# A change to a kernel

A Trainium2 kernel in raw Bass. Each change is traced through the code before it is run; then its result is given, and at the end why.

## The inputs

From the reference program:

~~~python
D_MODEL = 1024
BATCH = 1
SEQ = 1024
DEPTH = 1
N_MIXERS = 2
EPS = 1e-6
ATT_Q_HEADS = 16
ATT_KV_HEADS = 4
ATT_GROUP = ATT_Q_HEADS // ATT_KV_HEADS
ATT_HEAD_DIM = 64
WINDOW = 128
ATT_BLOCK = 128
REL_BUCKETS = 32
REL_MAX_DIST = 128
RET_HEADS = 4
RET_QK_DIM = D_MODEL // RET_HEADS
RET_V_DIM = 2 * RET_QK_DIM
RET_CHUNK = 128
ROPE_BASE = 10000.0
FFN_HIDDEN = -(-8 * D_MODEL // (3 * 256)) * 256
CHUNK = 64
N_MOD = 6
M_HEADS = 4
M_QK_DIM = 128
M_V_DIM = 256
M_QK_WIDTH = M_HEADS * M_QK_DIM
M_V_WIDTH = M_HEADS * M_V_DIM
CONV_WIDTH = 4
A_HEADS = 8
Q_LORA = 384
KV_LORA = 256
QK_NOPE = 128
QK_ROPE = 64
V_HEAD = 128
A_V_WIDTH = A_HEADS * V_HEAD
ROPE_THETA = 10000.0
Q_BLOCK = 128
N_BRANCHES = 2
IN_SIZES = (M_QK_WIDTH, M_QK_WIDTH, M_V_WIDTH, M_V_WIDTH, M_HEADS, M_HEADS,
            Q_LORA, KV_LORA, QK_ROPE, N_BRANCHES * D_MODEL)
D_IN = sum(IN_SIZES)
IN_SPLIT_POINTS = tuple(sum(IN_SIZES[:i + 1]) for i in range(len(IN_SIZES) - 1))
N_GROUPS = 4
def setup_inputs(seed=0):
    out = dict(first_inputs(seed))
    for name, value in second_inputs(seed + 1).items():
        if name != "x":
            out[name + "_2"] = value
    return out
def setup_inputs(seed=0):
    import zlib
    import numpy as np
    out = dict(_drawn_inputs(seed))
    spreads = {}
    factors = {'att_sink': 64.0,
     'mix_norm_pre': 3.931,
     'mix_norm_post': 2.864,
     'ffn_norm_pre': 2.675,
     'ffn_norm_post': 3.423,
     'mod_b_2': 3.458,
     'norm1_g_2': 8.0,
     'conv_b_2': 8.0,
     'igate_b_2': 64.0,
     'fgate_b_2': 7.545,
     'q_norm_g_2': 8.0,
     'kv_norm_g_2': 8.0,
     'w_uq_2': 3.751,
     'norm2_g_2': 5.39,
     'b_group_2': 7.762,
     'b_router_2': 8.0,
     'final_norm_g_2': 7.517}
    for name, (base, spread) in spreads.items():
        noise = np.random.default_rng([zlib.crc32(name.encode()), seed]).standard_normal(out[name].shape)
        drawn = base * np.exp(spread * noise) if base else spread * noise
        out[name] = __import__('jax').numpy.asarray(drawn.astype(out[name].dtype))
    for name, factor in factors.items():
        out[name] = (out[name] * factor).astype(out[name].dtype)
    return out
~~~

## The kernel

This version passes the check below. Parts that the changes do not touch are left out, as marked.

~~~python
from contextlib import ExitStack
import numpy as np
import concourse.bass as bass
from concourse import mybir
F32 = mybir.dt.float32
F32R = mybir.dt.float32r
I32 = mybir.dt.int32
U32 = mybir.dt.uint32
ACT = mybir.ActivationFunctionType
ALU = mybir.AluOpType
AX = mybir.AxisListType
P = 128
D = 1024
KD = D // P
S = 1024
# ... lines 16 to 19 left out
KF = FFN // P
# ... lines 21 to 23 left out
A_AT = X_AT + 32 * KIB
B_AT = A_AT + 64 * KIB
# ... lines 26 to 30 left out
class Chip:
    def __init__(self, nc, ctx):
        self.nc, self.sems = nc, []
        self.psum = ctx.enter_context(nc.psum_tensor("psum", [P, 8, HALF], F32))
        at = C_AT
        self.ones = self.place("ones", [P, P], F32, at)
        self.ident = self.place("ident", [P, P], F32, at + 512)
# ... lines 38 to 41 left out
        self.eps = self.place("eps", [P, 1], F32, at + 2176)
        self.x = self.place("x_res", [P, KD, S], F32, X_AT)
    def place(self, name, shape, dt, at):
        return self.nc.alloc_sbuf_tensor_at(name, shape, dt, offset=at)
    def sem(self, name):
# ... lines 47 to 52 stand in the diff
        self.nc.all_engine_barrier()
    def weights(self, name, kw, raw_at=None):
        at = W_AT if raw_at else W_AT + 8 * kw
        raw = self.place(name + "_w_raw", [P, 2, kw], F32, raw_at or W_AT)
        hi = self.place(name + "_w_hi", [P, 2, kw], F32R, at)
        lo = self.place(name + "_w_lo", [P, 2, kw], F32R, at + 8 * kw)
        return raw, hi, lo
    def weights_in_turns(self, name, kw, raw_at):
        raw = self.place(name + "_w_raw", [P, 2, kw], F32, raw_at)
        both = self.place(name + "_w_split", [P, 2, 2, kw], F32R, W_AT)
        return raw, both[:, :, 0, :], both[:, :, 1, :]
class FirstWeights:
    def __init__(self, chip, name, w_dram, kw, hi, lo, raw=None):
        self.chip, self.w_dram, self.hi, self.lo = chip, w_dram, hi, lo
        self.raw = chip.place(name + "_first_raw", [P, kw], F32, FREE_AT + 5 * KIB)[:] if raw is None else raw
# ... lines 68 to 79 left out
class NextProduct:
    EARLY = 6
    def __init__(self, chip, name, w_dram, w, halves, early=EARLY):
        self.early = early
        self.nc, self.w_dram, self.halves = chip.nc, w_dram, halves
        self.raw, self.hi, self.lo = (t[:, 0, :] for t in w)
        self.arrived, self.hi_made, self.lo_made = (chip.sem(f"{name}_next_{x}") for x in ("arrived", "hi_made", "lo_made"))
    def on_sp(self, sp):
        sp.dma_start(self.raw, self.w_dram[0, :, :]).then_inc(self.arrived, 16)
    def on_act(self, act):
        self.halves.round(range(0, 1))
        act.wait_ge(self.arrived, 16)
        self.nc.scalar.copy(self.hi, self.raw).then_inc(self.hi_made, 1)
        self.halves.round(range(1, self.early))
    def on_pool(self, pool):
        pool.wait_ge(self.hi_made, 1)
        self.nc.gpsimd.tensor_tensor(self.lo, self.raw, self.hi.bitcast(F32), ALU.subtract).then_inc(self.lo_made, 1)
    def on_dve(self, dve):
        self.halves.subtract(dve, range(0, self.early))
class LaterModulation:
    TILES, SPLIT = 8, 5
    def __init__(self, chip, name, w_dram, cond_at, mod_at, places, cols=384, slots=1):
        self.chip, self.w_dram, self.cond_at, self.mod_at, self.COLS, self.slots = chip, w_dram, cond_at, mod_at, cols, slots
# ... lines 103 to 110 left out
    def on_sp(self, sp, j, u):
# ... lines 112 to 125 left out
    def on_dve(self, dve, j, u):
# ... lines 127 to 145 left out
    def turn(self, pe, t, slot):
        pe.wait_ge(self.summed, KD * t + KD + KD * self.slots)
        n = self.COLS // P
        for m in range(n):
            mm = pe.matmul(self.chip.psum[:, 4, ds(n * t + m)], self.acc[slot][:, m * P:(m + 1) * P], self.chip.ones[:, 0:1],
# ... lines 151 to 167 left out
def rstd_steps(chip, name, width, n, bank, summed, out):
# ... lines 169 to 171 left out
    def on_dve(dve):
# ... lines 173 to 175 left out
    def on_act(act):
        act.wait_ge(summed, 1)
        nc.scalar.activation(out[:], sums, ACT.Sqrt, scale=1.0 / width, bias=chip.eps[:, 0:1]).then_inc(root, 1)
    return on_dve, on_act
def norm_modulate(chip, name, xs, n_k, n, load_x=None, update=None, gain=None, scale_col=None, shift_col=None,
# ... lines 181 to 192 left out
    if update:
        y, y_acc, *y_gate = update
# ... lines 195 to 197 left out
    def full(k):
        return whole[:, k, :] if whole is not None else ring[k % 4][:]
# ... lines 200 to 206 left out
    def free_ring(engine, k):
        if whole is None and k >= 4:
            engine.wait_ge(q["hi"], k - 3)
            engine.wait_ge(q["lo"], k - 3)
    with nc.Block() as block:
        @block.sync
        def _(sp):
            if beside:
                beside[0](sp)
            if load_x is not None:
                for u in range(4):
                    sp.dma_start(xs[:, 2 * u:2 * u + 2, :], load_x[:, 2 * u:2 * u + 2, :]).then_inc(x_in[u], 16)
            if store_x is not None:
# ... lines 220 to 222 left out
        def _(pe):
            if update:
                for h in range(nh):
                    mm = nc.tensor.matmul(chip.psum[:, 2 + h, :], chip.ones[:], y_acc[:, h * HALF:(h + 1) * HALF], start=True, stop=True)
                mm.then_inc(y_summed, 1)
            if gain is None:
# ... lines 229 to 231 left out
            for i in range(pairs):
# ... lines 233 to 236 left out
                for h in range(nh):
                    mm = nc.tensor.matmul(chip.psum[:, h, :], chip.ones[:], ring[2 * i % 4][:, h * HALF:(h + 1) * HALF],
# ... lines 239 to 241 left out
        def _(act):
            if update:
                act1(act)
            if gain is None:
                return
            for k in range(n_k):
                if load_x is not None:
                    act.wait_ge(x_in[k // 2], 16)
                if update:
# ... lines 251 to 257 left out
            for k in range(n_k):
                if k % 2 == 0:
                    act.wait_ge(q["t"], k + 1)
                    free_ring(act, k)
                    if scale_col is not None:
# ... lines 263 to 266 left out
                if whole is None:
# ... lines 268 to 270 left out
        def _(dve):
            if gain is not None:
                if scale_col is not None:
# ... lines 274 to 278 left out
            if update:
# ... lines 280 to 295 left out
            if gain is None:
# ... lines 297 to 305 left out
            for k in range(n_k + 2):
                if k < n_k:
# ... lines 308 to 311 left out
                    if k % 2 == 1:
                        dve.wait_ge(q["t"], n_t)
                        free_ring(dve, k)
                        if scale_col is not None:
                            nc.vector.tensor_scalar(full(k), tt[k % 4][:], coef[:, k:k + 1],
                                                    chip.mod[:, shift_col + k:shift_col + k + 1], ALU.mult, ALU.add).then_inc(q["full_d"], 1)
                        else:
# ... lines 319 to 327 stand in the diff
    n_kc = n_k // chunks
    w_raw, w_hi, w_lo = w or chip.weights(name, n_kc * P, raw_at)
    ready = 1 if w else 0
    w_in = [chip.sem(f"{name}_w_in0"), second_in or chip.sem(f"{name}_w_in1")]
    hi_made, lo_made, used = chip.sem(name + "_w_hi_made"), chip.sem(name + "_w_lo_made"), chip.sem(name + "_used")
    first_lo = chip.sem(name + "_first_lo")
    per = 2 * chunks
    two_early = halves is not None and halves.splits
    own_first = two_early and halves.pair
    second_early = halves is not None and halves.between is not None
# ... lines 338 to 340 left out
    tail = chunks * (n_m - 2 * (n_pairs - 1))
    def pairs(engine, body, unroll=False):
        if unroll:
# ... lines 344 to 349 left out
    def tiles(engine, j, steps, work):
        for u in range(steps // chunks):
            work(engine, j, u, sums(u), used, chunks * (2 * j + u + 1) + 2)
    with nc.Block() as block:
        @block.sync
        def _(sp):
# ... lines 356 to 363 left out
            def body(j, is_last, steps):
                for v in range(steps):
                    load(per * j + v, v % 2)
                    if on_sp and v % chunks == chunks - 1:
                        on_sp(sp, j, v // chunks)
            def loaded_body():
                for v in range(2 if second_in else 1, per):
                    load(v, v % 2)
                    if on_sp and v // chunks == 1 and v % chunks == 0:
                        on_sp(sp, 0, 0)
            def body_behind_loaded():
                for v in range(per):
                    load(per + v, v % 2)
                    if on_sp and v == 0:
                        on_sp(sp, 0, 1)
                    if second_sp and v % chunks == chunks - 1:
                        second_sp(sp, v // chunks)
                    if on_sp and v % chunks == chunks - 1:
                        on_sp(sp, 1, v // chunks)
# ... lines 383 to 392 left out
            if following:
                sp.wait_ge(hi_made, per * (n_pairs - 1) + tail + 1)
                sp.wait_ge(lo_made, per * (n_pairs - 1) + tail + 1)
                following.on_sp(sp)
# ... lines 397 to 399 left out
        def _(act):
            def split(slot, s, arrived):
                act.wait_ge(w_in[slot], arrived)
                act.wait_ge(used, s + 1)
                if second_free and isinstance(s, int) and s == 1:
                    second_free(act)
                nc.scalar.copy(w_hi[:, slot, :], w_raw[:, slot, :]).then_inc(hi_made, 1)
            if halves and halves.splits:
                halves.on_act(act, lambda slot=0: split(slot, slot, 16))
            else:
                if not ready:
                    split(0, 0, 16)
                if halves:
                    halves.on_act(act, (lambda: split(1, 1, 16)) if second_early else None)
            if "act" in start:
                start["act"](act)
            def body(j, is_last, steps):
                for v in range(steps):
                    if not (is_last and v == steps - 1) and not ((two_early or second_early) and isinstance(j, int) and j == 0 and v == 0):
                        split((v + 1) % 2, per * j + v + 1, 16 * (chunks * j + (v + 1) // 2 + 1))
                    if on_act and v % chunks == chunks - 1:
                        u = v // chunks
                        on_act(act, j, u, sums(u), used, chunks * (2 * j + u + 1) + 2)
            if second_early and not unroll:
# ... lines 424 to 427 left out
            else:
                pairs(act, body, unroll)
# ... lines 430 to 435 left out
        def _(pool):
            if "pool" in start:
                start["pool"](pool)
            def body(j, is_last, steps, first=False):
                for v in range(steps):
                    if first and v == 0:
# ... lines 442 to 446 left out
                    parts = 4 if chunks > 1 else 1
                    width = n_kc * P // parts
                    for part in range(parts):
                        cols = slice(part * width, (part + 1) * width)
                        last = nc.gpsimd.tensor_tensor(w_lo[:, v % 2, cols], w_raw[:, v % 2, cols], w_hi[:, v % 2, cols].bitcast(F32),
                                                       ALU.subtract)
                    last.then_inc(lo_made, 1)
                    if on_pool and v % chunks == chunks - 1:
                        u = v // chunks
                        on_pool(pool, j, u, sums(u), used, chunks * (2 * j + u + 1) + 2)
            body(0, False, per, first=True)
# ... lines 458 to 460 left out
            if following:
                following.on_pool(pool)
# ... lines 463 to 465 left out
        def _(dve):
# ... lines 467 to 469 left out
            if halves and halves.splits:
                halves.on_dve(dve, split_first)
            else:
                if not ready:
                    split_first()
                if halves:
                    halves.on_dve(dve)
            if "dve" in start:
                start["dve"](dve)
            if on_dve:
                pairs(dve, lambda j, is_last, steps: tiles(dve, j, steps, on_dve), unroll)
# ... lines 481 to 484 left out
                end["dve"](dve)
        @block.tensor
        def _(pe):
            pe.sem_inc(used, 2)
            pe.sem_inc(hi_made, 2 + ready)
# ... lines 490 to 495 stand in the diff
                    pe.wait_ge(lo_made, per * j + v + 3)
                    if c == 0:
                        banks_read(pe, j, u)
                    for k in range(n_kc):
                        for p3, (w, a) in enumerate(((w_hi, hi), (w_hi, lo), (w_lo, hi))):
                            if first:
                                halves.on_pe(pe, u, c * n_kc + k, p3)
                            for h in range(nh):
                                mm = nc.tensor.matmul(chip.psum[:, 2 * u + h, :], w[:, v % 2, k * P:(k + 1) * P],
                                                      (a[u] if isinstance(a, tuple) else a)[:, c * n_kc + k, h * HALF:(h + 1) * HALF],
                                                      start=(c == 0 and k == 0 and p3 == 0),
                                                      stop=(c == chunks - 1 and k == n_kc - 1 and p3 == 2))
                    mm.then_inc(used, 1)
                    if on_pe and c == chunks - 1:
# ... lines 510 to 514 left out
            elif halves and unroll and chunks > 1:
                for j in range(n_pairs):
                    body(j, j == n_pairs - 1, tail if j == n_pairs - 1 else per, first=j == 0)
            elif halves:
                body(0, False, per, first=True)
                with pe.Fori(1, n_pairs - 1) as j:
                    body(j, False, per)
                body(n_pairs - 1, True, tail)
            else:
# ... lines 524 to 533 stand in the diff
    squared, added, copied, coef_made = (chip.sem(f"{name}_{x}") for x in ("squared", "added", "copied", "coef_made"))
    x_in = chip.sem(name + "_x_in")
    def start_sp(sp):
        if beside:
            beside.start_sp(sp)
    def start_pe(pe):
# ... lines 540 to 551 left out
    y_ring = [chip.place(f"{name}_y{u}", [P, n], F32, FREE_AT + (7 + 4 * u) * KIB) for u in range(2)] if spill is not None else None
    y_sent = [chip.sem(f"{name}_y_sent{u}") for u in range(2)]
    def end_act(act):
        if spill is not None:
            for u in range(2):
                act.wait_ge(y_sent[u], 16 * KD // 2)
    def on_pe(pe, j, u):
        if beside:
            beside.on_pe(pe, j, u)
        if other:
            other.on_pe(pe, 2 * j + u)
    def end_sp(sp):
        if load_x is not None:
            sp.dma_start(chip.x[:], load_x).then_inc(x_in, 16)
            sp.wait_ge(x_in, 16)
    def on_act(act, j, u, sums, used, done):
        if gate_col is not None and u == 0 and not (isinstance(j, int) and j > 0):
            act.wait_ge(coef_made, 1)
        if following and 2 * j + u == KD - 1:
            act.wait_ge(used, done - 1)
            following.on_act(act)
# ... lines 573 to 575 left out
        if gate_col is None:
            nc.scalar.copy(tile_of(y, 2 * j + u), sums).then_inc(copied, 1)
        elif spill is None:
            nc.scalar.activation(tile_of(y, 2 * j + u), sums, ACT.Identity, scale=coef[:, ds(2 * j + u)]).then_inc(copied, 1)
        else:
# ... lines 581 to 584 left out
            act.dma_start(spill[2 * j + u, :, :], y_ring[u][:]).then_inc(y_sent[u], 16)
        if other:
            other.on_act(act, 2 * j + u)
    def start_dve(dve):
        if gate_col is not None:
# ... lines 590 to 592 left out
    def on_dve(dve, j, u, sums, used, done):
        if beside:
            beside.on_dve(nc.vector, j, u)
        if following and 2 * j + u == KD - 1:
            following.on_dve(dve)
        dve.wait_ge(squared, 2 * j + u + 1)
        dve.wait_ge(added, 2 * j + u + 1)
        nc.vector.tensor_tensor(acc[:], acc[:], sq[1 - u][:], ALU.add).then_inc(added, 1)
        if other:
            other.on_dve(dve, 2 * j + u)
    gemm(chip, name, w_dram, KD, n_k, hi, lo, n, lambda pe, j, u: pe.wait_ge(copied, 2 * j + u + 1),
# ... lines 604 to 610 stand in the diff
    G_LAST_AT = X_AT + 28 * KIB
    FIRST_ORDER = ("gate_a", "gate_b")
    ORDER = ("sum2", "sum1", "sum3", "sum4", "up_b")
    def __init__(self, chip, w_dram, w_out_dram, w_out, y, y_acc, x_dram, g_dram, m2_dram, s0_dram):
        self.chip, self.nc, self.w_dram, self.y, self.y_acc, self.x_dram = chip, chip.nc, w_dram, y, y_acc, x_dram
# ... lines 616 to 646 left out
        self.w_out = w_out
        self.out_raw = place("fi_out_raw", [P, KF // 2 * P], F32, A_AT + 56 * KIB)
        self.w_out_dram = w_out_dram
# ... lines 650 to 678 left out
    def on_sp(self, sp, early):
# ... lines 680 to 710 left out
        sp.dma_start(self.out_raw[:], self.w_out_dram[0, :, :]).then_inc(q["out_in"], 16)
# ... lines 712 to 729 left out
    def on_pe(self, pe):
        q, chip, mm_ = self.q, self.chip, self.nc.tensor.matmul
# ... lines 732 to 750 left out
        for half in range(2):
            mm_(chip.psum[:, 1 + half, :], chip.ones[:], self.y_acc[:, half * HALF:(half + 1) * HALF], start=True, stop=True)\
                .then_inc(q["y_summed"], 1)
        for k in range(KD):
            pe.wait_ge(q["squared"], k + 1)
            mm_(chip.psum[:, 3, :], chip.ones[:], self.sq[k % 2][:], start=(k == 0), stop=(k == KD - 1)).then_inc(q["used"], 1)
        for j in range(0, KF, 2):
            if j == 6:
                pe.wait_ge(q["added"], KD - 1)
                mm_(chip.psum[:, 5, :], chip.ones[:], self.sq_sum[:], start=True, stop=True).then_inc(q["summed1"], 1)
# ... lines 761 to 789 left out
    def on_act(self, act, early):
        q, nc, chip = self.q, self.nc, self.chip
# ... lines 792 to 898 left out
        for j in range(KF):
# ... lines 900 to 912 left out
            if j == 2:
                act.wait_ge(q["out_in"], 16)
                nc.scalar.copy(self.w_out[1][:, 0, :], self.out_raw[:]).then_inc(q["out_hi"], 1)
    def on_dve(self, dve, early):
        q, v, chip = self.q, self.nc.vector, self.chip
# ... lines 918 to 931 left out
        def update(k, half):
# ... lines 933 to 989 left out
        for k in range(KD):
            update(k, 0)
# ... lines 992 to 1010 left out
        for n in range(2 * KF):
# ... lines 1012 to 1019 left out
            elif n <= 10:
                if n <= 8:
                    update(n - 1, 1)
# ... lines 1023 to 1041 left out
        for j in range(KF):
# ... lines 1043 to 1093 left out
            if j == 2:
                dve.wait_ge(q["out_hi"], 1)
                v.tensor_tensor(self.w_out[2][:, 0, :], self.out_raw[:], self.w_out[1][:, 0, :].bitcast(F32), ALU.subtract)\
# ... lines 1097 to 1102 left out
    def run(self, early, second_in):
        q = self.q
        with self.nc.Block() as block:
            @block.sync
            def _(sp):
                store = self.on_sp(sp, early)
# ... lines 1109 to 1111 left out
                sp.dma_start(self.w_out[0][:, 1, :], self.w_out_dram[1, :, :]).then_inc(second_in, 16)
# ... lines 1113 to 1118 left out
            def _(act):
                self.on_act(act, early)
            @block.vector
            def _(dve):
                self.on_dve(dve, early)
class LoadTiles:
    def __init__(self, tiles, free, until):
        self.tiles, self.free, self.until = tiles, free, until
    def on_act(self, act, m):
        if 1 <= m <= len(self.tiles.tiles):
            self.tiles.load(act, lambda: act.wait_ge(self.free, self.until), (m - 1,))
    def on_dve(self, dve, m):
        pass
    def on_pe(self, pe, m):
        pass
class UpdateAndNorm:
    def __init__(self, chip, acc, y_dram, gain, scale_col, shift_col, x_dram):
        self.chip, self.acc, self.y_dram, self.gain, self.scale_col, self.shift_col, self.x_dram = \
# ... lines 1137 to 1149 left out
    def load_rows(self, sp, part):
# ... lines 1151 to 1153 left out
    def on_act(self, act, m):
# ... lines 1155 to 1171 left out
    def on_dve(self, dve, m):
# ... lines 1173 to 1208 left out
    def on_pe(self, pe, m):
        if m == 0:
            self.chip.nc.tensor.matmul(self.chip.psum[:, 5, :], self.chip.ones[:], self.acc[:], start=True, stop=True)\
                .then_inc(self.y_summed, 1)
        elif m == 5:
            pe.wait_ge(self.added, 7)
            self.chip.nc.tensor.matmul(self.chip.psum[:, 5, :], self.chip.ones[:], self.sum[:], start=True, stop=True)\
                .then_inc(self.summed, 1)
class LastNorm:
# ... lines 1218 to 1222 left out
        self.chip, self.y, self.y_acc, self.gain, self.scale_col, self.shift_col = chip, y, y_acc, gain, scale_col, shift_col
# ... lines 1224 to 1238 left out
    def first_pair(self, pe, w_hi, w_lo, hi, lo, w_lo_made, used):
        chip, mm_ = self.chip, self.chip.nc.tensor.matmul
        def products(u, k, h, start, stop, waits=None):
            for p3, (w, a) in enumerate(((w_hi, hi), (w_hi, lo), (w_lo, hi))):
                if waits is not None and p3 < 2:
# ... lines 1244 to 1254 left out
        mm_(chip.psum[:, 4, :], chip.ones[:], self.y_acc[:], start=True, stop=True).then_inc(self.y_summed, 1)
        early(range(0, 2))
        for k in range(KD):
            pe.wait_ge(self.squared, k + 1)
            mm_(chip.psum[:, 5, :], chip.ones[:], self.sq[k % 4][:], start=(k == 0), stop=(k == KD - 1)).then_inc(self.used, 1)
# ... lines 1260 to 1264 left out
    def on_act(self, act, split):
        chip = self.chip
# ... lines 1267 to 1294 left out
    def on_dve(self, dve, split_first):
        chip, v = self.chip, self.chip.nc.vector
# ... lines 1297 to 1331 left out
SECOND_EARLY = 8
def ffn(chip, w_in_dram, w_out_dram, mod_w_dram, att_y, att_acc, y_dram, x_dram, g_dram, m2_dram, s0_dram):
    w_out = chip.weights_in_turns("ffo", KF // 2 * P, A_AT + 16 * KIB)
# ... lines 1335 to 1337 left out
    gate_up = Sevenths(chip, w_in_dram, w_out_dram, w_out, att_y, att_acc, x_dram, g_dram, m2_dram, s0_dram)
    first = TileHalves(chip, "ff0g", g_dram[0], gate_up.g_sent[0],
                       ((range(0, 3), A_AT + 56 * KIB), (range(3, 7), A_AT), (range(7, 11), A_AT + 8 * KIB), (range(11, 15), X_AT + 16 * KIB),
                        (range(15, 19), A_AT), (range(19, 21), X_AT + 24 * KIB)),
                       g[0][:, :, 0, :], g[0][:, :, 1, :], first=Sevenths.EARLY, between=11,
                       last=(gate_up.g_last, gate_up.q["g0_made"], KF))
    second_in = chip.sem("ff0o_second_in")
    gate_up.run(first, second_in)
    second = TileHalves(chip, "ff1g", g_dram[1], gate_up.g_sent[1],
                        ((range(0, 6), X_AT), (range(6, 11), X_AT + 12 * KIB), (range(11, 16), X_AT + 22 * KIB), (range(16, 22), A_AT)),
                        g[1][:, :, 0, :], g[1][:, :, 1, :], first=SECOND_EARLY, between=SECOND_EARLY + 3)
    def later(half):
        return LaterModulation(chip, f"ff{half}m", mod_w_dram[8 * half:8 * half + 8, :, :], KD, (6 + 3 * half) * KD,
# ... lines 1351 to 1363 stand in the diff
BAND = 3 * P
BIG = -8.0e30
def token_major(chip, pe, a_hi, a_lo, w_hi, w_lo, n_k, width, before, summed, bank=0):
    nc = chip.nc
    for n in range(NB):
# ... lines 1369 to 1384 left out
        self.hi_made, self.lo_made = chip.sem("ba_hi_made"), chip.sem("ba_lo_made")
# ... lines 1386 to 1396 left out
def opening(chip, A, h_hi, h_lo, v, bias, bias_table_dram, weights):
# ... lines 1398 to 1429 left out
    with nc.Block() as block:
# ... lines 1431 to 1464 left out
        def _(pool):
            nc.gpsimd.memset(chip.ones[:], 1.0).then_inc(q["made"], 1)
            nc.gpsimd.memset(chip.eps[:], EPS).then_inc(q["made"], 1)
            nc.gpsimd.memset(chip.ident[:], 0.0).then_inc(q["zeroed"], 1)
            pool.wait_ge(q["zeroed"], 1)
            nc.gpsimd.affine_select(out=chip.ident[:], in_=chip.ident[:], compare_op=ALU.not_equal,
# ... lines 1471 to 1474 left out
        def _(pe):
            pe.wait_ge(q["made"], 3)
            for i in range(KD // 2):
                pe.wait_ge(q["paired"], i + 1)
                for n in range(2):
                    mm = nc.tensor.matmul(chip.psum[:, n, :], chip.ones[:], half(ring[2 * i % 4], n),
# ... lines 1481 to 1499 left out
            for n in range(2):
                mm = nc.tensor.matmul(chip.psum[0:1, n, :], chip.ones[:, 0:1], half(acc[:], n), start=False, stop=True)
            mm.then_inc(q["sh_rows"], 1)
            pe.wait_ge(q["sc_row"], 1)
            for m in range(KD):
                mm = nc.tensor.matmul(chip.psum[:, 5, SC + m:SC + m + 1], sc_row[0:1, m * P:(m + 1) * P], chip.ones[0:1, 0:1],
# ... lines 1506 to 1508 left out
            for m in range(KD):
                mm = nc.tensor.matmul(chip.psum[:, 6, SH + m:SH + m + 1], sh_row[0:1, m * P:(m + 1) * P], chip.ones[0:1, 0:1],
# ... lines 1511 to 1615 left out
def band_attention(chip, weights, sink_dram, h_hi, h_lo, bias, v, y, ahead):
# ... lines 1617 to 1654 left out
    with nc.Block() as block:
# ... lines 1656 to 1755 left out
        def _(pe):
# ... lines 1757 to 1779 left out
            def turn(j):
                nk = band(unit(j)[2])[1]
                for i in range(2):
# ... lines 1783 to 1786 left out
                    for c in range(nk):
                        mm = nc.tensor.transpose(chip.psum[:, TURN + i, c * P:(c + 1) * P],
                                                 pr[u % 6][:, 1 + c * P:1 + (c + 1) * P], chip.ident[:])
# ... lines 1790 to 1813 left out
class Halves:
    splits = False
    def __init__(self, chip, name, y, hi, lo, n_k, slot=0, first=0, between=None):
        self.between = between
        self.nc, self.y, self.hi, self.lo, self.n_k, self.slot, self.first = chip.nc, y, hi, lo, n_k, slot, first
        self.hi_made, self.lo_made = chip.sem(name + "_hi_made"), chip.sem(name + "_lo_made")
# ... lines 1820 to 1827 left out
    def on_act(self, act, second=None):
        if second:
            self.round(range(self.first, self.between))
            second()
            self.round(range(self.between, self.n_k))
        else:
            self.round(range(self.first, self.n_k))
    def on_dve(self, dve):
        self.subtract(dve, range(self.first, self.n_k))
# ... lines 1837 to 1839 left out
class LateHalves(Halves):
    def __init__(self, chip, name, y, hi, lo, n_k, steps, y_made, slot):
        super().__init__(chip, name, y, hi, lo, n_k, slot, between=5)
        self.steps, self.y_made = steps, y_made
    def on_act(self, act, second=None):
        for k in range(self.n_k):
            if k == self.between:
                second()
                act.wait_ge(self.y_made, 4 * XH + 1)
            self.nc.scalar.copy(self.hi[:, k, :], self.y[:, k, :]).then_inc(self.hi_made, 1)
    def on_dve(self, dve):
        for step in self.steps:
            step(dve, XH - 1, 1)
        super().on_dve(dve)
class TileHalves(Halves):
    def __init__(self, chip, name, g_dram, sent, groups, hi, lo, first, between, last=None):
        self.last = last
        super().__init__(chip, name, None, hi, lo, KF, first=first, between=between)
# ... lines 1858 to 1862 left out
    def raw(self, k):
        if self.last and k == KF - 1:
            return self.last[0][:]
# ... lines 1866 to 1874 left out
    def round(self, ks):
        for k in ks:
            if self.last and k == KF - 1:
                self.nc.scalar.wait_ge(self.last[1], self.last[2])
# ... lines 1879 to 1889 left out
def latents(chip, A, h_hi, h_lo, lat, ckv_hi, ckv_lo, key_hi, key_lo, table, sums, weights, halves, kept):
    nc = chip.nc
    KEY, GATES, CQ = KV_K, KV_K + 1, KV_K + 2
    raw_at = B_AT + 40 * KIB
# ... lines 1894 to 1909 left out
    def on_act(act, j, u, sums, used, done):
# ... lines 1911 to 1925 left out
    def on_dve(dve, j, u, sums, used, done):
# ... lines 1927 to 1958 left out
    def on_pe(pe, j, u):
        m = 2 * j + u
        if m == KEY:
            pe.wait_ge(q["paired"], 1)
            for h in range(2):
                mm = nc.tensor.matmul(chip.psum[:, 4 + h, :], chip.ones[:], sq[0][:, h * HALF:(h + 1) * HALF], start=True, stop=True)
# ... lines 1965 to 1970 left out
    gemm(chip, "lat", A["w_lat"], N_LAT, KD, h_hi, h_lo, S, lambda pe, j, u: pe.wait_ge(q["copied"], 2 * j + u + 1),
         on_act=on_act, on_dve=on_dve, on_pe=on_pe, start={"act": start_act},
         raw_at=raw_at, halves=halves, unroll=True)
class KeptRemainder:
# ... lines 1975 to 1978 left out
    def load(self, sp, first, end):
        sp.dma_start(self.tile[:, first:end, :].bitcast(F32), self.dram[:, first:end, :]).then_inc(self.back, 16)
# ... lines 1981 to 1990 left out
        self.w_in, self.hi_made, self.lo_made, self.vw_in, self.vw_hi = \
# ... lines 1992 to 2010 left out
        self.chip, self.w_dram, self.table_dram, self.kept = chip, w_dram, table_dram, kept
# ... lines 2012 to 2022 left out
        self.w_in, self.w_hi, self.w_lo, self.table_in, self.projected, self.made, self.hi_made, self.lo_made = \
# ... lines 2024 to 2089 left out
def latent_attention(chip, weights, queries, cq_raw, cq_sums, cq, ckv, key, y, ahead):
    nc = chip.nc
    WQ, WK = weights.WQ, weights.WK
    w_hi, w_lo, hi_made, lo_made = weights.hi, weights.lo, weights.hi_made, weights.lo_made
# ... lines 2094 to 2131 left out
    with nc.Block() as block:
# ... lines 2133 to 2289 left out
        def _(pe):
# ... lines 2291 to 2323 left out
            def turn(t):
# ... lines 2325 to 2329 left out
                for c in range(t % NB + 1):
                    mm = nc.tensor.transpose(chip.psum[:, TURN + c // 4, (c % 4) * P:(c % 4 + 1) * P],
                                             pr[t % 3][:, c * P:(c + 1) * P], chip.ident[:])
# ... lines 2333 to 2344 left out
            for i in range(2 * NB):
# ... lines 2346 to 2354 left out
                if i == 1:
                    for part in range(2):
                        for n in range(2):
                            mm = nc.tensor.matmul(chip.psum[:, 4 + n, :], chip.ones[:], cq_sums[part][:, n * HALF:(n + 1) * HALF],
# ... lines 2359 to 2385 left out
class GateRows:
    ONE, LI, F, T, B, G, M = range(7)
    def __init__(self, chip, gates, bias_dram, rows_dram, g_cols, first):
        self.chip, self.gates, self.bias_dram, self.rows_dram, self.g_cols = chip, gates, bias_dram, rows_dram, g_cols
        self.first = first
# ... lines 2391 to 2399 left out
    def on_act(self, act, j, u):
# ... lines 2401 to 2419 left out
        elif (j, u) == (7, 0):
            act.wait_ge(self.stored, 48)
            act.dma_start(self.g_blocks[:], self.rows_dram[2, :, :].rearrange("h (n p) -> (h n) p", p=P)).then_inc(self.g_in, 16)
            self.first.on_act(act)
    def on_dve(self, dve, j, u):
# ... lines 2425 to 2443 left out
        elif (j, u) == (7, 0):
            self.first.on_dve(dve)
    def end_sp(self, sp):
        sp.wait_ge(self.stored, 48)
        self.first.on_sp(sp)
    def end_pe(self, pe):
        n = XH * NB
        pe.wait_ge(self.g_in, 16)
        pe.transpose(self.chip.psum[:, 7, 0:n], self.g_blocks[:], self.chip.ident[0:n, 0:n]).then_inc(self.g_turned, 1)
# ... lines 2453 to 2455 left out
class FirstHeadWeights:
# ... lines 2457 to 2463 left out
    def on_sp(self, sp):
        for m in range(2):
            sp.dma_start(self.raw[:, m, :], self.w_dram[m, :, :]).then_inc(self.arrived[m], 16)
    def on_act(self, act):
# ... lines 2468 to 2470 left out
    def on_dve(self, dve):
# ... lines 2472 to 2474 left out
def mlstm(chip, first, part_stored, w_dram, wv_dram, conv_dram, rows_dram, g_cols, h_hi, h_lo, y, sums_dram, ahead):
# ... lines 2476 to 2480 left out
    raw, w_hi, w_lo = first.raw, first.hi, first.lo
# ... lines 2482 to 2494 left out
    later = chip.place("ml_later", [P, P], F32, FREE_AT + 17 * KIB)
# ... lines 2496 to 2508 left out
    def span(c, j):
        first = max(c * HALF, j * P)
        return first - c * HALF, (c + 1) * HALF - first
# ... lines 2512 to 2547 left out
    with nc.Block() as block:
# ... lines 2549 to 2551 left out
            sp.sem_inc(s_["lo_made"], 3)
# ... lines 2553 to 2580 left out
        def _(pool):
            nc.gpsimd.memset(zero[:], 0.0).then_inc(s_["zero_made"], 1)
            nc.gpsimd.memset(later[:], 0.0).then_inc(s_["later_made"], 1)
            pool.wait_ge(s_["later_made"], 1)
            nc.gpsimd.affine_select(out=later[:], in_=later[:], compare_op=ALU.is_ge, fill=1.0e30,
# ... lines 2586 to 2597 left out
            def body(h, more):
# ... lines 2599 to 2605 left out
                nc.gpsimd.tensor_tensor(m_cut[:].rearrange("p (n t) -> p n t", n=NB), m_row[:].rearrange("p (n t) -> p n t", n=NB),
                                        later[:].rearrange("p (o t) -> p o t", o=1).broadcast_to([P, NB, P]),
# ... lines 2608 to 2704 left out
        def _(pe):
            with pe.Fori(0, XH) as h:
# ... lines 2707 to 2728 left out
                for u in range(NU + 1):
# ... lines 2730 to 2736 left out
                    if u >= 1:
# ... lines 2738 to 2745 left out
                        if j == 4 * c + 3:
                            pe.wait_ge(s_["added"], NU * h + x + 1)
                            nc.tensor.matmul(chip.psum[:, 2 + 3 * c + XV, :], chip.ones[:], wsum[:, c, :],
                                             start=True, stop=True).then_inc(s_["totalled"], 1)
    return steps, s_["y_made"]
def merge(chip, name, w_dram, h, branch, out, part_dram, last, halves, beside=None, w=None, following=None):
# ... lines 2752 to 2756 left out
    def on_act(act, j, u, sums, used, done):
        if u == 0:
            act.wait_ge(used, done)
            act.wait_ge(mixed, j + 1)
            if last:
                act.wait_ge(added, j + 1)
            nc.scalar.activation(th[:], sums, ACT.Tanh, scale=0.5).then_inc(th_made, 1)
            if last:
                act.dma_start(part[:], part_dram[ds(j), :, :].rearrange("m p t -> p (m t)")).then_inc(part_in, 16)
            if following and isinstance(j, int) and j == KD - 1:
                following.on_act(act)
        elif not last:
            act.wait_ge(mixed, j + 2)
            act.dma_start(part_dram[ds(j), :, :].rearrange("m p t -> p (m t)"), mix[:, 0, :]).then_inc(stored, 16)
        if beside:
            beside.on_act(act, j, u)
    def on_dve(dve, j, u, sums, used, done):
        if u == 0 and following and isinstance(j, int) and j == KD - 1:
            following.on_dve(dve)
        if u == 1:
            dve.wait_ge(used, done)
            dve.wait_ge(th_made, j + 2)
            if last:
# ... lines 2780 to 2783 left out
            if last:
# ... lines 2785 to 2787 left out
        if beside:
            beside.on_dve(dve, j, u)
# ... lines 2790 to 2801 left out
    def start_sp(sp):
        if last:
# ... lines 2804 to 2806 left out
        if not last:
            sp.sem_inc(stored, 16)
    def end_sp(sp):
        if beside:
            beside.end_sp(sp)
# ... lines 2812 to 2818 stand in the diff
    coef = chip.place("go_coef", [P, KD], F32, FREE_AT)
    acc = chip.place("go_acc", [P, S], F32, FREE_AT + 4 * KIB)
    sq = [chip.place(f"go_sq{u}", [P, S], F32, FREE_AT + (8 + 4 * u) * KIB) for u in range(2)]
    halved, added, squared, summed = (chip.sem("go_" + x) for x in ("halved", "added", "squared", "summed"))
    x_in = [chip.sem(f"go_x_in{u}") for u in range(2)]
    def start_sp(sp):
# ... lines 2825 to 2828 left out
    def on_sp(sp, j, u):
# ... lines 2830 to 2835 left out
    def on_act(act, j, u, sums, used, done):
# ... lines 2837 to 2844 left out
    def on_dve(dve, j, u, sums, used, done):
        dve.wait_ge(used, done)
        dve.wait_ge(x_in[u], 16 * j + 32)
        nc.vector.scalar_tensor_tensor(tile_of(chip.x, 2 * j + u), sums, coef[:, ds(2 * j + u)], tile_of(chip.x, 2 * j + u),
                                       ALU.mult, ALU.add).then_inc(added, 1)
        dve.wait_ge(squared, 2 * j + u + 1)
# ... lines 2851 to 2857 stand in the diff
N_MORE = (TOPK * S - NE) // P
N_BLK = NE + N_MORE
N_OUT = G + NE
FAR = 1000.0
def norm_route(chip, gain, scale_col, shift_col, wr_dram, br_dram, h, h_tm_dram, x_tm, slot_w, more_rows, token_ids,
               xg, raw, squares, gate_col, gate_r, weights, in_blk, of_blk, go_on):
# ... lines 2864 to 2881 left out
    both = chip.place("ro_both", [P, TOPK, NB, NE], F32, FREE_AT + 9 * KIB)
# ... lines 2883 to 2910 left out
    with nc.Block() as block:
# ... lines 2912 to 2953 left out
        def _(pe):
            def turn(t):
# ... lines 2956 to 2958 left out
                for k in range(KD):
                    mm = nc.tensor.transpose(chip.psum[:, 4 + 2 * (t % 2) + k // 4, (k % 4) * P:(k % 4 + 1) * P],
                                             src[:, k, i * P:(i + 1) * P], chip.ident[:])
                mm.then_inc(q["turned"], 1)
            for n in range(2):
                nc.tensor.matmul(chip.psum[:, n, :], chip.ones[:], half(squares[0], n), start=True, stop=False)
                nc.tensor.matmul(chip.psum[:, n, :], chip.ones[:], half(squares[1], n), start=False, stop=True)\
                    .then_inc(q["summed"], 1)
            pe.wait_ge(q["diag_made"], 1)
            for n in range(2):
                mm = nc.tensor.matmul(chip.psum[:, 2 + n, :], chip.ones[:], diag[:, 4 * n:4 * n + 4, :].rearrange("p k t -> p (k t)"),
# ... lines 2970 to 2982 left out
            for i in range(NB):
                mm = nc.tensor.transpose(chip.psum[:, 0, i * N_OUT:(i + 1) * N_OUT], lgt[:, i * P:(i + 1) * P],
                                         chip.ident[0:N_OUT, 0:N_OUT])
# ... lines 2986 to 2993 left out
            nc.tensor.matmul(chip.psum[:, 1, 0:NB * NE], chip.ones[:], o32[:, 3, :, :].rearrange("p t e -> p (t e)"),
                             start=False, stop=True)
            nc.tensor.matmul(chip.psum[:, 2, 0:NE], chip.ones[:], csum[:, :, NB - 1], start=True, stop=True)\
# ... lines 2997 to 3007 left out
        def _(act):
# ... lines 3009 to 3019 left out
            nc.scalar.activation(warm[:], chip.ones[:, 0:1], ACT.Sqrt)
# ... lines 3021 to 3044 left out
        def _(dve):
# ... lines 3046 to 3052 left out
            v.tensor_tensor(diag, chip.ident[:].rearrange("p (o t) -> p o t", o=1).broadcast_to([P, KD, P]),
# ... lines 3054 to 3096 left out
            v.tensor_tensor(o32[:, 3, :, :], csum[:].rearrange("p e t -> p t e"), m, ALU.subtract).then_inc(q["before"], 1)
# ... lines 3098 to 3108 left out
            link(v.tensor_tensor_scan(c32[:, 2, :], chip.ones[:, 0:NE], c32[:, 0, :], 0.0,
# ... lines 3110 to 3156 left out
        for _ in range(2):
# ... lines 3158 to 3196 left out
def experts_programs(chip, raw, xg, h_tm_dram, sums_dram, more_rows, token_ids, slot_w, weights, in_blk, of_blk, combine):
# ... lines 3198 to 3233 left out
    def on_sp(sp, route):
# ... lines 3235 to 3243 left out
        combine.on_sp(sp)
# ... lines 3245 to 3276 left out
    def on_pe(pe, route):
        pe.wait_ge(route["copied"], 2 * NB)
        def turn_x(i):
# ... lines 3280 to 3282 left out
            for k in range(KD):
                mm = nc.tensor.transpose(chip.psum[:, 2 + k // 4, (k % 4) * P:(k % 4 + 1) * P], xg[i % 3][:, k * P:(k + 1) * P],
                                         chip.ident[:])
# ... lines 3286 to 3313 left out
        def turn_a(i):
            pe.wait_ge(q["a_made"], i + 1)
            for n in range(DC):
                mm = nc.tensor.transpose(psum_a(i)[:, n * P:(n + 1) * P], a_tm[:, n * P:(n + 1) * P], chip.ident[:])
# ... lines 3318 to 3335 left out
    def on_act(act):
# ... lines 3337 to 3390 left out
        combine.on_act(act)
    def on_dve(dve, t_stored):
# ... lines 3393 to 3444 left out
        combine.on_dve(dve, psum_o)
    return {"sp": on_sp, "pool": on_pool, "pe": on_pe, "act": on_act, "dve": on_dve}
class Combine:
# ... lines 3448 to 3451 left out
    def __init__(self, chip, x_tm, gate_r, token_ids, sums_dram, final_dram, out_dram):
        self.chip, self.x_tm, self.gate_r, self.sums_dram, self.final_dram, self.out_dram = \
            chip, x_tm, gate_r, sums_dram, final_dram, out_dram
        last = expert_order()[N_BLK - 1]
        self.last_ids = token_ids[:, last:last + 1]
# ... lines 3457 to 3483 left out
    def on_sp(self, sp):
# ... lines 3485 to 3498 left out
    def residual(self, pe, i):
        for s in range(2):
            self.chip.nc.tensor.matmul(self.bank(i, s), self.chip.ident[:], self.x_tm[:, i, s * HALF:(s + 1) * HALF],
# ... lines 3502 to 3508 left out
    def earlier_blocks(self, pe, i):
        for s in range(2):
            mm = self.chip.nc.tensor.matmul(self.bank(i, s), self.chip.ident[:], self.tile(i)[:, s * HALF:(s + 1) * HALF],
# ... lines 3512 to 3540 left out
    def start_act(self, act):
        self.chip.nc.scalar.activation(self.warm[:], self.chip.ones[:, 0:1], ACT.Sqrt)
    def on_act(self, act):
# ... lines 3544 to 3560 left out
    def on_dve(self, dve, psum_o):
# ... lines 3562 to 3593 left out
def two_blocks(nc, A):
    with ExitStack() as ctx:
        chip = Chip(nc, ctx)
        low = 32 * KIB
        bias_rows = nc.dram_tensor("bias_rows", [AH, HALF], F32).ap()
        x_mid = nc.dram_tensor("x_mid", [P, KD, S], F32).ap()
        part = nc.dram_tensor("merged_part", [KD, P, S], F32).ap()
        decay_rows = nc.dram_tensor("decay_rows", [3, XH, S], F32).ap()
        h_tm = nc.dram_tensor("h_token_major", [S, D], F32).ap()
        sums = nc.dram_tensor("expert_sums", [S, D], F32).ap()
# ... lines 3604 to 3636 left out
        last = LastNorm(chip, *ff_last, chip.gains[:, 4, :], 56, 48, h[0], h[1], x_mid)
# ... lines 3638 to 3659 left out
        merge(chip, "gm", A["w_merge_m"], h, branch_s, merged, part, last=True,
              halves=LateHalves(chip, "ml_s", branch, branch_s[0], branch_s[1], KD, steps, y_made, slot=1), w=gm_w,
              following=NextProduct(chip, "go", A["w_out"], go_w, me_s))
# ... lines 3663 to 3681 left out
    def feature_tiles(w, chunks=1):
# ... lines 3683 to 3749 left out
        "w_out": feature_tiles(I["w_out_2"][0]),
# ... lines 3751 to 3769 left out
~~~

## The check

Each version is built for the chip and then run in the instruction-level simulator with its race detector on. The run must end, and the outputs must be finite and agree with the reference within bounds. A version can fail by a data race, a semaphore race, a deadlock, NaN or inf, wrong values, a read of memory that it has not written, or a refusal by the build. The simulator fills memory that was never written with NaN and refuses most reads of bytes that still belong to an earlier tile.

## Change 1, to the kernel above

~~~diff
--- before.py
+++ after.py
@@ -47,6 +47,9 @@
         s = self.nc.alloc_semaphore(name=name)
         self.sems.append(s)
         return s
+    def keep_busy(self, pe, n):
+        for _ in range(n):
+            pe.matmul(self.psum[:, 6, 0:P], self.ones[:], self.ident[:], start=True, stop=True)
     def renew_semaphores(self):
         self.nc.clear_and_free_semaphores(self.sems)
         self.sems = []
@@ -319,9 +322,10 @@
                             nc.vector.tensor_scalar(full(k), tt[k % 4][:], coef[:, k:k + 1], None, ALU.mult).then_inc(q["full_d"], 1)
                 if whole is None and 2 <= k and k - 2 < n_k:
                     make_lo(nc.vector, k - 2)
+FILL = (4, 6)
 def gemm(chip, name, w_dram, n_m, n_k, hi, lo, n, banks_read, on_act=None, on_dve=None, on_pool=None,
          on_sp=None, on_pe=None, start=None, end=None, chunks=1, raw_at=None, halves=None, unroll=False, w=None, ahead=None,
-         following=None, second_sp=None, second_in=None, second_free=None):
+         following=None, second_sp=None, second_in=None, second_free=None, idle=None):
     nc = chip.nc
     start, end = start or {}, end or {}
     nh = n // HALF
@@ -490,6 +494,8 @@
             pe.sem_inc(lo_made, 2 + ready)
             if "pe" in start:
                 start["pe"](pe)
+            if idle:
+                chip.keep_busy(pe, idle[0])
             def body(j, is_last, steps, first=False):
                 for v in range(steps):
                     u, c = v // chunks, v % chunks
@@ -524,10 +530,12 @@
                 pairs(pe, body, unroll)
             if "pe" in end:
                 end["pe"](pe)
+            if idle:
+                chip.keep_busy(pe, idle[1])
 def tile_of(t, i):
     return t[:, ds(i), :].rearrange("p m t -> p (m t)")
 def project(chip, name, w_dram, n_k, hi, lo, n, y, acc, post_gain, gate_col, chunks=1, raw_at=None, load_x=None, beside=None, halves=None,
-            spill=None, other=None, w=None, unroll=False, second_sp=None, second_in=None, second_free=None, following=None):
+            spill=None, other=None, w=None, unroll=False, second_sp=None, second_in=None, second_free=None, following=None, idle=None):
     nc = chip.nc
     sq = [chip.place(f"{name}_sq{u}", [P, n], F32, FREE_AT + (5 + 4 * u) * KIB) for u in range(2)]
     coef = chip.place(name + "_coef", [P, KD], F32, FREE_AT + 13 * KIB + 256)
@@ -604,7 +612,7 @@
          on_act=on_act, on_dve=on_dve, on_sp=beside and beside.on_sp, on_pe=on_pe,
          start={"dve": start_dve, "sp": start_sp, "pe": start_pe},
          end={"sp": end_sp, "dve": end_dve, "pe": end_pe, "act": end_act},
-         second_in=second_in, chunks=chunks, raw_at=raw_at, halves=halves, unroll=unroll or other is not None, w=w, following=following, second_sp=second_sp, second_free=second_free)
+         second_in=second_in, chunks=chunks, raw_at=raw_at, halves=halves, unroll=unroll or other is not None, w=w, following=following, second_sp=second_sp, second_free=second_free, idle=idle)
 class Sevenths:
     EARLY = 7
     G_AT = A_AT + 32 * KIB
@@ -1351,13 +1359,13 @@
                                (B_AT + 56 * KIB, A_AT + 27 * KIB))
     project(chip, "ff0o", w_out_dram, KF, g[0][:, :, 0, :], g[0][:, :, 1, :], HALF, None, acc[0], chip.gains[:, 3, :], 40, chunks=2,
             beside=later(0), spill=y_dram, halves=first, w=w_out, second_in=second_in, unroll=True, second_free=gate_up.g_left,
-            other=LoadTiles(second, first.lo_made, KF), following=NextProduct(chip, "ff1o", w_out_dram, w_out, second, SECOND_EARLY))
+            other=LoadTiles(second, first.lo_made, KF), following=NextProduct(chip, "ff1o", w_out_dram, w_out, second, SECOND_EARLY), idle=FILL)
     update = UpdateAndNorm(chip, acc[0], y_dram, chip.gains[:, 4, :], 56, 48, x_dram)
     def load_rows(sp, part):
         sp.wait_ge(second.lo_made, KF)
         update.load_rows(sp, part)
     project(chip, "ff1o", w_out_dram, KF, g[1][:, :, 0, :], g[1][:, :, 1, :], HALF, y, acc[1], chip.gains[:, 3, :], 40, chunks=2,
-            beside=later(1), other=update, halves=second, w=w_out, unroll=True, second_sp=load_rows)
+            beside=later(1), other=update, halves=second, w=w_out, unroll=True, second_sp=load_rows, idle=FILL)
     return y, acc[1]
 AH, AG, DH = 16, 4, 64
 HPG = AH // AG
@@ -2812,7 +2820,7 @@
     gemm(chip, name, w_dram, 2 * KD, KD, (h[0], branch[0]), (h[1], branch[1]), S,
          lambda pe, j, u: pe.wait_ge((th_made, mixed)[u], j + 1), on_act=on_act, on_dve=on_dve,
          start={"dve": start_dve, "sp": start_sp, "pe": start_pe}, end={"sp": end_sp, "dve": end_dve, "pe": end_pe},
-         halves=halves, unroll=beside is not None, w=w, following=following)
+         halves=halves, unroll=beside is not None, w=w, following=following, idle=FILL)
     return stored
 def gated_output(chip, w_dram, hi, lo, gate_col, load_x, halves, w):
     nc = chip.nc
@@ -2851,7 +2859,7 @@
         dve.wait_ge(summed, 2 * j + u + 1)
         nc.vector.tensor_tensor(acc[:], acc[:], sq[1 - u][:], ALU.add).then_inc(summed, 1)
     gemm(chip, "go", w_dram, KD, KD, hi, lo, S, lambda pe, j, u: pe.wait_ge(added, 2 * j + u + 1),
-         on_act=on_act, on_dve=on_dve, on_sp=on_sp, start={"act": start_act, "dve": start_dve, "sp": start_sp, "pe": start_pe}, halves=halves, w=w)
+         on_act=on_act, on_dve=on_dve, on_sp=on_sp, start={"act": start_act, "dve": start_dve, "sp": start_sp, "pe": start_pe}, halves=halves, w=w, idle=FILL)
     return acc, sq[1]
 G, EPG, TOPK, DE = 4, 8, 2, 256
 NE = G * EPG
~~~

### Trace

1. The diff, in order.
 - `Chip.keep_busy(pe, n)` is new. It issues `n` fp32 matmuls into `self.psum[:, 6, 0:P]`, that is bank 6, columns 0..127, all partitions. It reads `ones` and `ident`, and has no wait and no increment.
 - `FILL = (4, 6)` is new, and `gemm` gains `idle=None`.
 - In `gemm`'s tensor program, `keep_busy(pe, idle[0])` comes after `start["pe"]` and before the products.
 - In the same program, `keep_busy(pe, idle[1])` comes after `end["pe"]`.
 - `project` gains `idle` and passes it on.
 - `ff0o` and `ff1o` pass `idle=FILL`.
 - `merge` always passes `idle=FILL`, so every merge is affected, "gm" among them.
 - `gated_output` ("go") passes `idle=FILL`.

2. Operand legality. `self.ones[:]` is `[P, P]` F32 in SBUF as stationary operand, and `self.ident[:]` is `[P, P]` F32 as moving operand. The output is 128 fp32 columns, 512 bytes of a 2 KiB bank. Both inputs have the same dtype and start at partition 0. The Trainium skill requires a matmul output to fit one PSUM bank, and this one does. Passing matmuls already use `ones` with fp32 operands. The build has no ground for refusal here.

3. Who writes `ones` and `ident` before the first filler? `opening` does, on Pool: `nc.gpsimd.memset(chip.ones[:], 1.0)`, then the memset and `affine_select` of `chip.ident`. `norm_route`, after the changed products, still transposes with `chip.ident[:]`, so those bytes stay live throughout. No unwritten read arises.

4. Do the fillers disturb counts? In `gemm` the increment `mm.then_inc(used, 1)` is attached to the `mm` of the products, and the filler results are discarded. `used`, `hi_made` and `lo_made` keep their values. Semaphores are unaffected, and since no filler waits, no new cycle of waits is possible.

5. Bank 6 inside the gemm products. The output is `chip.psum[:, 2 * u + h, :]`. For u = 0, h = 0..1 it is banks 0 and 1, and for u = 1 banks 2 and 3. With n = HALF, nh = 1, giving banks 0 and 2. None is bank 6.

6. Bank 6 in the side programs of `ff0o` and `ff1o`. `LaterModulation.turn` writes `chip.psum[:, 4, ...]`, and `UpdateAndNorm.on_pe` writes bank 5 at m = 0 and m = 5. `LoadTiles.on_pe` does nothing. `GateRows.end_pe`, beside a merge, transposes into bank 7. A start flag clears written-bits only for its own bank and the quadrants touched, so a filler in bank 6 leaves open groups in banks 4, 5 and 7 alone. The printed FFN lines are clean. `project`'s `start_pe` and `end_pe` are left out.

7. Does work from an earlier stage still use PSUM when one of these gemms starts? The merge "gm" is called with `halves=LateHalves(chip, "ml_s", branch, branch_s[0], branch_s[1], KD, steps, y_made, slot=1)`. `steps, y_made` is what `mlstm` returns: `return steps, s_["y_made"]`. `LateHalves.on_dve` runs
 `for step in self.steps: step(dve, XH - 1, 1)`
 inside the gm gemm. So the last pieces of mlstm for head 3, second half, are executed by VectorE in the gm block, not in mlstm's block. Any barrier between the two blocks stands before these steps, not after.

8. Which banks hold that half's data? The mlstm tensor program has
 `nc.tensor.matmul(chip.psum[:, 2 + 3 * c + XV, :], chip.ones[:], wsum[:, c, :], ...)`.
 With 8 banks and c in 0..1, `M_V_DIM = 256` gives XV = 256 / 128 = 2. For c = 0 the total is in bank 4, for c = 1 in bank 7. The stride of 3 per c fits two value tiles plus one total: c = 0 has banks 2, 3, 4 and c = 1 has banks 5, 6, 7. The value-product lines are left out, but the printed index leaves exactly banks 5 and 6 as value slots 0 and 1 of c = 1, in front of its total at bank 7.

9. Is argument `1` of the deferred step that c? The gm gemm itself fills banks 0..3 as soon as its operands and weights allow. Its `banks_read` waits only on `(th_made, mixed)`. Leaving c = 0 (banks 2, 3, 4) to the deferred steps would put it in the way of banks 2 and 3. Leaving c = 1 (banks 5, 6, 7) fits a gemm that stays in 0..3. The count agrees: `act.wait_ge(self.y_made, 4 * XH + 1)` has four units per head, two halves times two value tiles, and stands before tile k = 5, ahead of head 3's tiles 6 and 7. So the steps consume the numerators in banks 5 and 6 and the total in bank 7, and write head 3's y. The body of `steps` is left out, so this is inferred from indices, not read from the line.

10. The order in gm, by hand. PE: `pe.sem_inc(used, 2)`, `pe.sem_inc(hi_made, 2 + ready)`, `pe.sem_inc(lo_made, 2 + ready)`, `start["pe"]`, then four matmuls into bank 6, columns 0..127, with start=True. DVE: after its start, `halves.on_dve(dve)` runs the steps, reading bank 6 across its columns for c = 1. Does anything make PE wait for them? `keep_busy` has no `wait_ge`. The first printed wait on the PE is the one in `body`, after the fillers. `start_pe` of merge is left out; it receives no halves object and `merge` is not given `y_made` except inside `halves`, so a wait there on the steps is improbable.

11. The consequence. Each filler computes ones.T @ ident, a block of 1.0, so if it lands first it overwrites 128 tokens of head 3's numerator. If it lands at the same time, the Trainium skill says that a TensorE write against a VectorE access to one bank and quadrant is a collision error. Either way the accesses are a PE write and a DVE read of the same PSUM bytes, with nothing between them. That is an unordered pair, whichever comes first in simulated time.

12. The remaining places. The six trailing fillers in gm wait for nothing themselves, but the PE reached them through products needing `halves.on_pe` for all tiles. Those tiles follow the deferred steps, so the end fillers are ordered behind the reads. In "go" the halves come from `me_s`, with no mlstm steps. `norm_route`, later, writes bank 6 by PE transposes with `4 + 2 * (t % 2) + k // 4`, in order on the same queue. These close.

13. Weighing. The operands are legal, the counts are untouched and the FFN gemms look clean. The fault is met at the first fillers of the "gm" merge: PE writes bank 6 while VectorE's deferred steps for (head 3, half 1) have still to read it. The race detector should report this before any values are compared; wrong values would be the second outcome. The doubt left is in the unseen bodies of `steps` and merge's `start_pe`. The forecast is a data race on PSUM bank 6.

Verdict before the run: it fails with a data race (chance of passing: 14 in 100).

### Result

The version failed with a data race.

~~~text
PsumBankConflict: PSUM bank conflict (core 0): DVE READ(psum) and the earlier PE WRITE(psum) both use PSUM bank 6, partitions 0-31, and nothing orders them: the earlier instruction is PE instruction #9336 and engine DVE is only synchronized with PE instructions through #9332.
Prior Instruction I-18996 :  PE Matmult out=[dt.float32@psum_set+3072:[[4096, 128], [1, 128]]] in=[dt.float32@ident_50_set:[[128, 128], [1, 128]], dt.float32@ones_49_set:[[128, 128], [1, 128]]] start_tensor_calc=True stop_tensor_calc=True tile_size=(128, 128) tile_position=(0, 0) 
Current Instruction I-18913 : DVE TensorTensor out=[dt.float32@ml_t1_17371_set+512:[[1024, 128], [1, 512]]] in=[dt.float32@psum_set+3072:[[4096, 128], [1, 512]], dt.float32@ml_rc_17370_set+512:[[1024, 128], [1, 512]]] op=AluOpType.mult  update:S[ml_t_made]++1
~~~

## Trying a fix

Step 10 found it. PE #9336 is likely the last opening filler of "gm". DVE, ordered only through #9332, reads all 512 columns of bank 6 (offset 3072) in a deferred mlstm step. Those fillers need another bank: 0, which the gemm's own first product overwrites.

~~~diff
--- before.py
+++ after.py
@@ -48,7 +48,7 @@
         self.sems.append(s)
         return s
-    def keep_busy(self, pe, n):
+    def keep_busy(self, pe, n, bank=6):
         for _ in range(n):
-            pe.matmul(self.psum[:, 6, 0:P], self.ones[:], self.ident[:], start=True, stop=True)
+            pe.matmul(self.psum[:, bank, 0:P], self.ones[:], self.ident[:], start=True, stop=True)
     def renew_semaphores(self):
         self.nc.clear_and_free_semaphores(self.sems)
@@ -496,5 +496,5 @@
                 start["pe"](pe)
             if idle:
-                chip.keep_busy(pe, idle[0])
+                chip.keep_busy(pe, idle[0], *idle[2:])
             def body(j, is_last, steps, first=False):
                 for v in range(steps):
@@ -2821,5 +2821,5 @@
          lambda pe, j, u: pe.wait_ge((th_made, mixed)[u], j + 1), on_act=on_act, on_dve=on_dve,
          start={"dve": start_dve, "sp": start_sp, "pe": start_pe}, end={"sp": end_sp, "dve": end_dve, "pe": end_pe},
-         halves=halves, unroll=beside is not None, w=w, following=following, idle=FILL)
+         halves=halves, unroll=beside is not None, w=w, following=following, idle=FILL + (0,) if last else FILL)
     return stored
 def gated_output(chip, w_dram, hi, lo, gate_col, load_x, halves, w):
~~~

The opening fillers of "gm" leave bank 6, and the first product into bank 0 follows them on the same queue with start=True. The closing fillers stay in bank 6, behind products that need the tiles made after the deferred reads. No count changes. The risk is a left-out deferred step that reads bank 0, or a later filler in "go" whose conflict this one hid; both look unlikely. Chance of passing: 86 in 100.

The patched version passed the check.

The run confirms that the race is gone and no later one appears; the patched version was not run on a chip. The patch cures the fault: it adds no wait and keeps all four opening fillers. It gives up nothing of the change. That no deferred step reads bank 0, and that `halves.on_pe` holds back the closing fillers, were guesses at left-out lines, and the pass fits both.

## Why change 1 failed

The deciding rule is in the message and in the Trainium skill's PSUM page: two engines' accesses to one bank and quadrant must be ordered. Before the change the printed gm products wrote banks 0 to 3, so nothing in them touched bank 6 under the deferred read.

A chip would be harmed too: an overlap raises a collision and spoils reads, and a filler landing first leaves 1.0 in 128 columns still to be read.

The trace in hindsight. The forecast was right, by the real cause. Steps 7 to 10 decided it. Step 10 has one slip that does not change the outcome: it puts `halves.on_dve(dve)` after VectorE's start, but the printed `gemm` calls it before `start["dve"](dve)`.

Steps 8 and 9 inferred the bank layout and the meaning of the argument `1` from indices, with the bodies left out; the message confirms bank 6, and the offset of 512 in `ml_t1` fits value slot 1. Step 10 guessed that merge's unseen `start_pe` has no wait on the steps; the message shows no such order. The unseen `halves.on_pe` behind step 12 is supported by the patched version, which keeps the six trailing fillers in bank 6 and passes.

To carry over. When unsynchronized filler matmuls are added at the head of a stage, list the PSUM banks that work deferred from the previous stage still reads or writes in the new stage's other engine programs, not only the banks of the new stage's own products.
